# Sum-of-squares for the RMS norms moved from VectorE adds to PSUM accumulation on TensorE in the PLE and pool stages, with the PLE's PSUM banks reassigned

A Trainium2 kernel in Tile, reviewed for correctness before it was run.

## The reference

~~~python
import math
import jax, jax.numpy as jnp
from jax import lax
import numpy as np
D_MODEL = 1024
BATCH = 1
SEQ = 1024
DEPTH = 2
PLE_DIM = 256
N_EVEN = (DEPTH + 1) // 2
N_ODD = DEPTH // 2
S5_WIDTH = D_MODEL // 2
S5_GROUP = 16
S5_GROUPS = S5_WIDTH // S5_GROUP
S5_STATE = 64
SB_HEAD_DIM = 64
SB_HEADS = (D_MODEL // 2) // SB_HEAD_DIM
SB_WIDTH = SB_HEADS * SB_HEAD_DIM
MIX_WIDTH = S5_WIDTH + SB_WIDTH
IN_WIDTH = S5_WIDTH + 3 * SB_WIDTH
Q_BLOCK = 128
POOL_WINDOWS = (2, 4, 8, 16)
POOL_GROUP = D_MODEL // len(POOL_WINDOWS)
D_FF = 4 * D_MODEL
EPS = 1e-6
DT_MIN = 1e-3
DT_MAX = 1e-1
kernel_name = "hybrid_s5_stickbreak_pool_trunk"
def rms_norm(x, gain):
    xf = x.astype(jnp.float32)
    y = xf * lax.rsqrt(jnp.mean(xf * xf, axis=-1, keepdims=True) + EPS)
    return (y * gain.astype(jnp.float32)).astype(x.dtype)
def _cmul(ar, ai, br, bi):
    return ar * br - ai * bi, ar * bi + ai * br
def _s5_combine(earlier, later):
    a1r, a1i, b1r, b1i = earlier
    a2r, a2i, b2r, b2i = later
    ar, ai = _cmul(a2r, a2i, a1r, a1i)
    cr, ci = _cmul(a2r, a2i, b1r, b1i)
    return ar, ai, cr + b2r, ci + b2i
def s5_mixer(u, lam_re, lam_im, log_dt, b_re, b_im, c_re, c_im, d, w_glu):
    bsz, seqlen, _ = u.shape
    f32 = jnp.float32
    uf = u.astype(f32)
    ug = uf.reshape(bsz, seqlen, S5_GROUPS, S5_GROUP)
    lr = lam_re.astype(f32)
    li = lam_im.astype(f32)
    dt = jnp.exp(log_dt.astype(f32))[:, None]
    mag = jnp.exp(lr * dt)
    abar_r = mag * jnp.cos(li * dt)
    abar_i = mag * jnp.sin(li * dt)
    den = lr * lr + li * li
    nr = abar_r - 1.0
    ni = abar_i
    fr = (nr * lr + ni * li) / den
    fi = (ni * lr - nr * li) / den
    br = b_re.astype(f32)
    bi = b_im.astype(f32)
    bbar_r = fr[..., None] * br - fi[..., None] * bi
    bbar_i = fr[..., None] * bi + fi[..., None] * br
    bu_r = jnp.einsum('blgh,gph->blgp', ug, bbar_r)
    bu_i = jnp.einsum('blgh,gph->blgp', ug, bbar_i)
    a_r = jnp.broadcast_to(abar_r, bu_r.shape)
    a_i = jnp.broadcast_to(abar_i, bu_i.shape)
    _, _, x_r, x_i = lax.associative_scan(_s5_combine, (a_r, a_i, bu_r, bu_i), axis=1)
    y = (jnp.einsum('blgp,ghp->blgh', x_r, c_re.astype(f32))
         - jnp.einsum('blgp,ghp->blgh', x_i, c_im.astype(f32)))
    y = y.reshape(bsz, seqlen, S5_WIDTH) + d.astype(f32) * uf
    y = jax.nn.gelu(y)
    y = y * jax.nn.sigmoid(y @ w_glu.astype(f32))
    return y.astype(u.dtype)
def stick_breaking_attention(q, k, v):
    bsz, nh, seqlen, dh = q.shape
    n_blocks = seqlen // Q_BLOCK
    scale = dh ** -0.5
    qf = q.astype(jnp.float32)
    kf = k.astype(jnp.float32)
    q_blocks = qf.reshape(bsz, nh, n_blocks, Q_BLOCK, dh).transpose(2, 0, 1, 3, 4)
    key_pos = jnp.arange(seqlen)
    def one_block(args):
        qb, blk = args
        z = jnp.einsum('bhqd,bhkd->bhqk', qb, kf) * scale
        q_pos = blk * Q_BLOCK + jnp.arange(Q_BLOCK)
        causal = key_pos[None, :] < q_pos[:, None]
        log_beta = jax.nn.log_sigmoid(z)
        log_1m_beta = jnp.where(causal, jax.nn.log_sigmoid(-z), 0.0)
        tail = lax.cumsum(log_1m_beta, axis=3, reverse=True) - log_1m_beta
        w = jnp.where(causal, jnp.exp(log_beta + tail), 0.0)
        return jnp.einsum('bhqk,bhkd->bhqd', w.astype(v.dtype), v)
    out = lax.map(one_block, (q_blocks, jnp.arange(n_blocks)))
    return out.transpose(1, 2, 0, 3, 4).reshape(bsz, nh, seqlen, dh)
def causal_window_mean(x, window):
    seqlen = x.shape[1]
    cs = jnp.cumsum(x, axis=1)
    shifted = jnp.pad(cs, ((0, 0), (window, 0), (0, 0)))[:, :seqlen]
    count = jnp.minimum(jnp.arange(seqlen) + 1, window).astype(jnp.float32)
    return (cs - shifted) / count[None, :, None]
def pool_mixer(h, pool_w, pool_scale):
    bsz, seqlen, _ = h.shape
    hf = h.astype(jnp.float32)
    outs = []
    for g, window in enumerate(POOL_WINDOWS):
        xg = hf[..., g * POOL_GROUP:(g + 1) * POOL_GROUP]
        outs.append(causal_window_mean(xg, window) - xg)
    y = jnp.stack(outs, axis=2)
    y = jnp.einsum('blgc,gcd->blgd', y, pool_w.astype(jnp.float32))
    y = y.reshape(bsz, seqlen, D_MODEL) * pool_scale.astype(jnp.float32)
    return y.astype(h.dtype)
def even_mixer(h, ln, w_in, lam_re, lam_im, log_dt, b_re, b_im, c_re, c_im, d, w_glu,
               q_gain, k_gain, w_out):
    bsz, seqlen, _ = h.shape
    hn = rms_norm(h, ln)
    proj = hn @ w_in
    u = proj[..., :S5_WIDTH]
    q, k, v = jnp.split(proj[..., S5_WIDTH:], 3, axis=-1)
    to_heads = lambda t: t.reshape(bsz, seqlen, SB_HEADS, SB_HEAD_DIM).transpose(0, 2, 1, 3)
    q = rms_norm(to_heads(q), q_gain)
    k = rms_norm(to_heads(k), k_gain)
    v = to_heads(v)
    sb = stick_breaking_attention(q, k, v).transpose(0, 2, 1, 3).reshape(bsz, seqlen, SB_WIDTH)
    s5 = s5_mixer(u, lam_re, lam_im, log_dt, b_re, b_im, c_re, c_im, d, w_glu)
    mixed = jnp.concatenate([s5, sb.astype(s5.dtype)], axis=-1)
    return mixed @ w_out
def setup_inputs(seed: int = 0) -> dict:
    key = jax.random.key(seed)
    ks = jax.random.split(key, 32)
    f32 = jnp.float32
    nrm = lambda k, shape, scale: scale * jax.random.normal(k, shape, f32)
    gain = lambda k, shape: 1.0 + 0.01 * jax.random.normal(k, shape, f32)
    n = jnp.arange(S5_STATE, dtype=f32)
    return {
        'x': nrm(ks[0], (BATCH, SEQ, D_MODEL), 1.0),
        'p': nrm(ks[1], (DEPTH, BATCH, SEQ, PLE_DIM), 1.0),
        'ln_mix_even': gain(ks[2], (N_EVEN, D_MODEL)),
        'w_in_even': nrm(ks[3], (N_EVEN, D_MODEL, IN_WIDTH), D_MODEL ** -0.5),
        's5_lambda_re': -0.5 + nrm(ks[4], (N_EVEN, S5_GROUPS, S5_STATE), 0.01),
        's5_lambda_im': jnp.pi * n + nrm(ks[5], (N_EVEN, S5_GROUPS, S5_STATE), 0.01),
        's5_log_dt': jax.random.uniform(ks[6], (N_EVEN, S5_GROUPS), f32,
                                        math.log(DT_MIN), math.log(DT_MAX)),
        's5_b_re': nrm(ks[7], (N_EVEN, S5_GROUPS, S5_STATE, S5_GROUP), (2.0 * S5_GROUP) ** -0.5),
        's5_b_im': nrm(ks[8], (N_EVEN, S5_GROUPS, S5_STATE, S5_GROUP), (2.0 * S5_GROUP) ** -0.5),
        's5_c_re': nrm(ks[9], (N_EVEN, S5_GROUPS, S5_GROUP, S5_STATE), S5_STATE ** -0.5),
        's5_c_im': nrm(ks[10], (N_EVEN, S5_GROUPS, S5_GROUP, S5_STATE), S5_STATE ** -0.5),
        's5_d': nrm(ks[11], (N_EVEN, S5_WIDTH), 1.0),
        's5_w_glu': nrm(ks[12], (N_EVEN, S5_WIDTH, S5_WIDTH), S5_WIDTH ** -0.5),
        'sb_q_gain': gain(ks[13], (N_EVEN, SB_HEAD_DIM)),
        'sb_k_gain': gain(ks[14], (N_EVEN, SB_HEAD_DIM)),
        'w_out_even': nrm(ks[15], (N_EVEN, MIX_WIDTH, D_MODEL), MIX_WIDTH ** -0.5),
        'ln_mix_odd': gain(ks[16], (N_ODD, D_MODEL)),
        'pool_w': nrm(ks[17], (N_ODD, len(POOL_WINDOWS), POOL_GROUP, POOL_GROUP), POOL_GROUP ** -0.5),
        'pool_scale': gain(ks[18], (N_ODD, D_MODEL)),
        'ln_mlp': gain(ks[19], (DEPTH, D_MODEL)),
        'w_mlp_up': nrm(ks[20], (DEPTH, D_MODEL, D_FF), D_MODEL ** -0.5),
        'w_mlp_down': nrm(ks[21], (DEPTH, D_FF, D_MODEL), 0.5 * D_FF ** -0.5),
        'ln_ple': gain(ks[22], (DEPTH, D_MODEL)),
        'w_ple_gate': nrm(ks[23], (DEPTH, D_MODEL, D_MODEL), D_MODEL ** -0.5),
        'w_ple_up': nrm(ks[24], (DEPTH, PLE_DIM, D_MODEL), PLE_DIM ** -0.5),
    }
def reference(x, p, ln_mix_even, w_in_even, s5_lambda_re, s5_lambda_im, s5_log_dt,
              s5_b_re, s5_b_im, s5_c_re, s5_c_im, s5_d, s5_w_glu, sb_q_gain, sb_k_gain,
              w_out_even, ln_mix_odd, pool_w, pool_scale, ln_mlp, w_mlp_up, w_mlp_down,
              ln_ple, w_ple_gate, w_ple_up):
    h = x
    for i in range(DEPTH):
        j = i // 2
        if i % 2 == 0:
            h = h + even_mixer(h, ln_mix_even[j], w_in_even[j], s5_lambda_re[j], s5_lambda_im[j],
                               s5_log_dt[j], s5_b_re[j], s5_b_im[j], s5_c_re[j], s5_c_im[j],
                               s5_d[j], s5_w_glu[j], sb_q_gain[j], sb_k_gain[j], w_out_even[j])
        else:
            h = h + pool_mixer(rms_norm(h, ln_mix_odd[j]), pool_w[j], pool_scale[j])
        hn = rms_norm(h, ln_mlp[i])
        h = h + jnp.square(jax.nn.relu(hn @ w_mlp_up[i])) @ w_mlp_down[i]
        gate = jax.nn.sigmoid(rms_norm(h, ln_ple[i]) @ w_ple_gate[i])
        h = h + (p[i] @ w_ple_up[i]) * gate
    return h
_first_inputs = setup_inputs
def setup_inputs(seed=0):
    import zlib
    import numpy as np
    out = dict(_first_inputs(seed))
    spreads = {}
    factors = {'ln_mix_even': 8.0,
     's5_lambda_re': 8.0,
     's5_lambda_im': 2.906,
     's5_log_dt': 2.973,
     's5_b_re': 4.093,
     's5_b_im': 4.098,
     's5_c_re': 4.078,
     's5_c_im': 4.103,
     'sb_q_gain': 8.0,
     'sb_k_gain': 8.0,
     'ln_mix_odd': 8.0,
     'pool_scale': 8.0,
     'ln_mlp': 8.0,
     'ln_ple': 8.0}
    for name, (base, spread) in spreads.items():
        noise = np.random.default_rng([zlib.crc32(name.encode()), seed]).standard_normal(out[name].shape)
        drawn = base * np.exp(spread * noise) if base else spread * noise
        out[name] = __import__('jax').numpy.asarray(drawn.astype(out[name].dtype))
    for name, factor in factors.items():
        out[name] = (out[name] * factor).astype(out[name].dtype)
    return out
_narrow_inputs = setup_inputs
def setup_inputs(seed=0):
    out = dict(_narrow_inputs(seed))
    wider = {'p': 3.02,
     's5_lambda_re': 12.0,
     'ln_mix_odd': 7.88,
     'pool_scale': 7.99,
     'ln_mlp': 4.56,
     'ln_ple': 12.0,
     'w_ple_gate': 4.49,
     'w_ple_up': 3.01}
    for name, times in wider.items():
        mean = out[name].mean()
        out[name] = (mean + times * (out[name] - mean)).astype(out[name].dtype)
    return out
_drawn_inputs = setup_inputs
def setup_inputs(seed=0):
    import zlib
    import numpy as np
    out = dict(_drawn_inputs(seed))
    spreads = {}
    factors = {'s5_lambda_re': 200.0,
     's5_lambda_im': 30.76,
     's5_log_dt': 29.568,
     's5_b_re': 40.712,
     's5_b_im': 41.304,
     's5_c_re': 40.776,
     's5_c_im': 41.048}
    for name, (base, spread) in spreads.items():
        noise = np.random.default_rng([zlib.crc32(name.encode()), seed]).standard_normal(out[name].shape)
        drawn = base * np.exp(spread * noise) if base else spread * noise
        out[name] = __import__('jax').numpy.asarray(drawn.astype(out[name].dtype))
    for name, factor in factors.items():
        out[name] = (out[name] * factor).astype(out[name].dtype)
    return out
~~~

## The kernel before

This version passed the check below.

Parts that the change does not touch are left out, as marked.

~~~python
import itertools
import math
from contextlib import ExitStack
import numpy as np
import concourse.bass as bass
import concourse.tile as tile
from concourse import mybir
from concourse.masks import make_identity
F32 = mybir.dt.float32
F32R = mybir.dt.float32r
BF16 = mybir.dt.bfloat16
I32 = mybir.dt.int32
AF = mybir.ActivationFunctionType
ALU = mybir.AluOpType
PSUM = bass.MemoryType.PSUM
P = 128
SEQ = 1024
HT = 512
EPS = 1e-6
LN2_HI = 0.693359375
LN2_LO = -2.12194440e-4
PIO2_1 = 1.5703125
PIO2_2 = 4.837512969970703125e-4
PIO2_3 = 7.549789948768648e-8
MAGIC = 12582912.0
NEG = -1.0e30
CST, CST_N = {}, 0
# ... lines 28 to 30 left out
GAIN_N = 62
G_EVEN, G_ODD, G_POOL, G_MLP, G_PLE = 0, 8, 16, (24, 32), (40, 48)
class Kern:
    def __init__(self, ctx, tc, A):
        self.tc, self.nc, self.A = tc, tc.nc, A
        self.sb = ctx.enter_context(tc.tile_pool(name="sb", bufs=1))
        self.hi = ctx.enter_context(tc.tile_pool(name="hi", bufs=1))
        self.ps = ctx.enter_context(tc.tile_pool(name="ps", bufs=1, space=PSUM))
        self.bufs = dict(t2=3, acc=2, u=26, at=8, wq=4, r0=1, r1=1, wr=2, wh=8, mm=2, z=2, b=2, av=1, st=1)
        self.n = 0
    def t(self, shape, tag, dt=F32, name=None, bufs=None):
# ... lines 42 to 45 left out
        return pool.tile(shape, dt, tag=tag, name=f"{name or tag}_{self.n}", bufs=bufs)
# ... lines 47 to 50 left out
    def p(self, shape, tag, dt=F32):
        self.n += 1
        return self.ps.tile(shape, dt, tag=tag, name=f"{tag}_{self.n}", bufs=self.bufs[tag])
    def const(self, shape, name, dt=F32):
        return self.hi.tile(shape, dt, tag="c_" + name, name=name, bufs=1)
# ... lines 56 to 145 left out
    def s5_params(self):
# ... lines 147 to 166 left out
        S = self.s5_small
# ... lines 168 to 178 left out
        AR, AI = AR2[:, :, 0, :], AI2[:, :, 0, :]
# ... lines 180 to 285 left out
    def s5_pass(self, gt):
# ... lines 287 to 289 left out
        Y = self.Y[gt]
# ... lines 291 to 309 left out
        for m in range(4):
            for ri in range(2):
                nc.tensor.matmul(pk[0:32, m], self.BD[:, m, ri, :], ca[:, 2 * m + ri].rearrange("p j h -> p (j h)"),
                                 start=(ri == 0), stop=(ri == 1))
        nc.scalar.copy(out=kt, in_=pk[0:32])
# ... lines 315 to 318 left out
        M = self.a([P, 8, P], "M")
# ... lines 320 to 325 left out
        VT = self.t([P, 8, P], "wq", name="VT")
        for hb in range(2):
            pt = self.p([P, 4, P], "z")
            for i in range(4):
                nc.tensor.transpose(pt[:, i], vs[:, 4 * hb + i].rearrange("p r h -> p (r h)"), self.ident)
            nc.scalar.copy(out=VT[:, 4 * hb:4 * hb + 4], in_=pt)
        yield
        uT = self.t([P, 8, 8, 16], "wq", name="uT")
        for hb in range(2):
            pt = self.p([P, 4, P], "z")
            for i in range(4):
                nc.tensor.transpose(pt[:, i], Y[:, 4 * hb + i, :], self.ident)
            r1 = 7 - 4 * hb
            dst = uT[:, :, r1 - 3:r1 + 1, :][:, :, ::-1, :].rearrange("p g r h -> p r g h")
            nc.scalar.copy(out=dst, in_=pt.rearrange("p r (g h) -> p r g h", h=16))
        yield
        U = self.a([P, 8, P], "U")
        for hb in range(2):
            pt = self.p([P, 4, P], "z")
            for i in range(4):
                nc.tensor.transpose(pt[:, i], uT[:, 4 * hb + i].rearrange("p r h -> p (r h)"), self.ident)
            nc.scalar.copy(out=U[:, 4 * hb:4 * hb + 4], in_=pt)
        yield
        co, si = tab[:, 0], tab[:, 1]
        V = []
        for ri in range(2):
            pv = self.p([P, 4, P], "z")
            for gl in range(8):
                m, g2 = gl // 2, gl % 2
                nc.tensor.matmul(pv[64 * g2:64 * g2 + 64, m], VT[:, 2 * m + ri, 64 * g2:64 * g2 + 64], U[:, gl],
                                 start=True, stop=True)
            V.append(pv)
        yield
        tt = lambda e, o, a, b, op: e.tensor_tensor(out=o, in0=a, in1=b, op=op)
        W, S = (self.t([P, 2, 4, P], "wq", name=nm) for nm in "WS")
        for ri in range(2):
            a, b = W[:, 0], W[:, 1]
            tt(v, a, V[ri], co, ALU.mult)
            tt(v, b, V[1 - ri], si, ALU.mult)
            tt(v, a, a, b, ALU.add if ri == 0 else ALU.subtract)
            for m in range(4):
                v.tensor_tensor_scan(out=S[:, ri, m], data0=self.mag8[:, 4 * gt + m:4 * gt + m + 1].to_broadcast([P, P]),
                                     data1=a[:, m], initial=0.0, op0=ALU.mult, op1=ALU.add)
            yield
        X = self.a([P, 2, 4, P], "X")
        g.memset(X[:, :, :, 0:1], 0.0)
        n = P - 1
        for ri in range(2):
            o, b = X[:, ri, :, 1:], W[:, ri, :, 0:n]
            tt(v, o, S[:, ri, :, 0:n], co[:, :, 0:n], ALU.mult)
            tt(g, b, S[:, 1 - ri, :, 0:n], si[:, :, 0:n], ALU.mult)
            tt(v, o, o, b, ALU.subtract if ri == 0 else ALU.add)
            yield
        yT = self.t([P, 8, 8, 16], "wq", name="yT")
        for g2 in range(2):
            py = self.p([P, 4, P], "z")
            rows = slice(64 * g2, 64 * g2 + 64)
            for m in range(4):
                gl = 2 * m + g2
                nc.tensor.matmul(py[:, m], U[:, gl], M[:, gl], start=True, stop=False)
                for ri in range(2):
                    nc.tensor.matmul(py[:, m], X[rows, ri, m, :],
                                     ca[rows, 2 * m + ri].rearrange("p j h -> p (j h)"),
                                     start=False, stop=(ri == 1))
# ... lines 390 to 392 left out
        for hb in range(2):
            pt = self.p([P, 4, P], "z")
            for i in range(4):
                nc.tensor.transpose(pt[:, i], yT[:, 4 * hb + i].rearrange("p g h -> p (g h)"), self.ident)
            self.last_y = nc.scalar.copy(out=Y[:, 4 * hb:4 * hb + 4, :], in_=pt)
        yield
    def split(self, src, hi, lo, hi_eng="a", lo_eng="v"):
        nc = self.nc
        if hi_eng == "a":
            nc.scalar.copy(out=hi, in_=src)
        else:
            nc.vector.tensor_copy(out=hi, in_=src)
        e = nc.vector if lo_eng == "v" else nc.gpsimd
        e.tensor_tensor(out=lo, in0=src, in1=hi.bitcast(F32), op=ALU.subtract)
    def act(self, K, name, tag="u"):
        out = []
        for k in range(0, K, 2):
            tg = tag if isinstance(tag, str) else tag[k // 2]
            hi, lo = (self.t([P, 2, HT], tg, F32R, name + e) for e in "hl")
            out += [(hi[:, i, :], lo[:, i, :]) for i in range(2)]
        return out
    def wload(self, src, K, tags=("wr", "wh"), hi_eng="a"):
        raw = self.t([P, 1024], tags[0], name="wr")
        hi, lo = (self.t([P, 1024], tags[1], F32R, name="w") for _ in range(2))
        self.nc.sync.dma_start(out=raw, in_=src)
        self.split(raw, hi, lo, hi_eng)
        return tuple(t.rearrange("p (k n) -> p k n", k=K) for t in (hi, lo))
    def gemm(self, ps, w, m, x, first=True, last=True, turn=0, going=False):
        K = len(x)
        cs = slice(m * P, (m + 1) * P)
        for n in range(K):
            k = (n + turn) % K
            (wh, wl), (xh, xl) = (w[0][:, k, cs], w[1][:, k, cs]), x[k]
            for i, (a, b) in enumerate(((wh, xh), (wl, xh), (wh, xl))):
                self.nc.tensor.matmul(ps, a, b, start=(first and n == 0 and i == 0),
                                      stop=(last and n == K - 1 and i == 2), skip_group_check=going)
    def gemm_wide(self, ps, w, x):
        for k in range(8):
            xh, xl = x[k]
            for i in range(3):
                for p, (wh, wl) in zip(ps, w):
                    a, b = ((wh, xh), (wl, xh), (wh, xl))[i]
                    self.nc.tensor.matmul(p, a[:, k], b, start=(k == 0 and i == 0), stop=(k == 7 and i == 2))
    def norm_add(self, hf, x, add_eng):
        nc = self.nc
        if self.acc[hf] is None:
            self.acc[hf] = self.t([P, HT], "acc")
            nc.scalar.activation(out=self.acc[hf], in_=x, func=AF.Square)
        else:
            sq = self.t([P, HT], "t2", name="sq")
            nc.scalar.activation(out=sq, in_=x, func=AF.Square)
            e = nc.vector if add_eng == "v" else nc.gpsimd
            e.tensor_tensor(out=self.acc[hf], in0=self.acc[hf], in1=sq, op=ALU.add)
    def rsqrt(self, ps, n, out):
        nc, v = self.nc, self.nc.vector
        a = self.t([P, HT], "t2", name="ra")
        nc.scalar.activation(out=a, in_=ps, func=AF.Ln, bias=self.eps, scale=1.0 / n)
        nc.scalar.activation(out=out, in_=a, func=AF.Exp, scale=-0.5)
        nc.scalar.activation(out=a, in_=out, func=AF.Square)
        v.scalar_tensor_tensor(out=a, in0=ps, scalar=n * EPS, in1=a, op0=ALU.add, op1=ALU.mult)
        v.tensor_scalar(out=a, in0=a, scalar1=-0.5 / n, scalar2=1.5, op0=ALU.mult, op1=ALU.add)
        v.tensor_tensor(out=out, in0=out, in1=a, op=ALU.mult)
    def norm_end(self, hf):
        ps = self.p([P, HT], "st")
        self.nc.tensor.matmul(ps, self.ones, self.acc[hf], start=True, stop=True)
        self.r[hf] = self.t([P, HT], f"r{hf}")
        self.rsqrt(ps, 1024.0, self.r[hf])
    def order(self, ins, after):
        if after is not None:
            self.tc.add_manual_dep(ins.ins, after.ins.name, mybir.DependencyInfo(
                mybir.DependencyClass.NoSync, mybir.DependencyReason.DATA), reason="order")
    def gained(self, x, gcol, hi, lo):
        g = self.gain[:, gcol:gcol + 1]
        self.nc.scalar.activation(out=hi, in_=x, func=AF.Copy, scale=g)
        self.nc.vector.scalar_tensor_tensor(out=lo, in0=x, scalar=g, in1=hi.bitcast(F32), op0=ALU.mult, op1=ALU.subtract)
    def plain(self, hf, k, x, out):
        if self.open[hf] % 8 == 0:
            self.acc[hf] = None
        self.open[hf] += 1
        g = self.gain[:, G_PLE[1] + k:G_PLE[1] + k + 1]
        self.nc.scalar.activation(out=out, in_=x, func=AF.Copy, scale=g)
        self.norm_add(hf, x, "v")
    def final(self, hf, k, x, gcol, add_eng="v", tag="u"):
        if self.open[hf] % 8 == 0:
            self.acc[hf], self.xg[hf] = None, self.act(8, "xg", tag)
        self.open[hf] += 1
        self.gained(x, gcol + k, *self.xg[hf][k])
        self.norm_add(hf, x, add_eng)
    def load_x(self, hf, after=None):
        x = []
        for k in range(0, 8, 2):
            t = self.u([P, 2, HT], "x")
            self.order(self.nc.sync.dma_start(out=t, in_=self.A["x"][hf][:, k:k + 2, :]), after)
            x += [t[:, 0, :], t[:, 1, :]]
        return x
    def proj_u(self):
        nc = self.nc
        self.gain = self.const([P, GAIN_N], "gain")
        nc.sync.dma_start(out=self.gain[:, 0:60], in_=self.A["gain"])
        x = [[self.u([P, 2, HT], "x") for _ in range(4)] for hf in range(2)]
        load = lambda hf, k: nc.sync.dma_start(out=x[hf][k], in_=self.A["x"][hf][:, 2 * k:2 * k + 2, :])
        w = [[self.t([P, 1024], tag, dt) for tag, dt in (("wr", F32), ("at", F32R), ("at", F32R))] for _ in range(2)]
        def wpart(i, b):
            raw, hi, lo = (t[:, b * HT:(b + 1) * HT] for t in w[i])
            nc.sync.dma_start(out=raw, in_=self.A["w_in"][i][:, b * HT:(b + 1) * HT])
            self.split(raw, hi, lo)
        for k in range(4):
            if k == 0:
                for i in range(2):
                    nc.sync.dma_start(out=x[0][0][:, i, :], in_=self.A["x"][0][:, i, :])
                    self.final(0, i, x[0][0][:, i, :], G_EVEN, "g")
                    for j in range(2):
                        wpart(j, i)
                continue
            load(0, k)
            for i in range(2):
                self.final(0, 2 * k + i, x[0][k][:, i, :], G_EVEN, "g")
        w = [tuple(t.rearrange("p (k n) -> p k n", k=8) for t in hl[1:]) for hl in w]
        for j in (2, 3):
            w.append(self.wload(self.A["w_in"][j], 8, ("wr", ("at", "wq")[j - 2])))
        self.consts()
        for k in range(4):
            load(1, k)
        ps = [self.p([P, HT], tag) for tag in "zzbb"]
        self.gemm_wide(ps[0:2], w[0:2], self.xg[0])
        self.norm_end(0)
        self.gemm_wide(ps[2:4], w[2:4], self.xg[0])
        for k in range(8):
            self.final(1, k, x[1][k // 2][:, k % 2, :], G_EVEN, "v")
        for j in range(4):
            self.put_u(0, j, ps[j])
        for j in range(4):
            ps = self.p([P, HT], "mm")
            self.gemm(ps, w[j], 0, self.xg[1])
            if j == 0:
                self.norm_end(1)
            self.put_u(1, j, ps)
            yield
    def proj(self, hf, m0, put, ws):
        for j in range(4):
            ps = self.p([P, HT], "mm")
            self.gemm(ps, next(ws), 0, self.xg[hf])
            put(hf, j, ps)
            yield
    def ahead(self, n, loads):
        ready = [load() for load in loads[:n]]
        for i in range(len(loads)):
            yield ready.pop(0)
            if i + n < len(loads):
                ready.append(loads[i + n]())
    def put_u(self, hf, j, ps):
        sp = lambda x: x.rearrange("p (c t) -> p c t", t=8)
        self.nc.vector.tensor_tensor(out=self.Y[j][:, :, 64 * hf:64 * hf + 64].rearrange("p t c -> p c t"),
                                     in0=sp(ps), in1=sp(self.r[hf]), op=ALU.mult)
    def qk_dst(self, which, hf, j):
        return (self.k if which else self.q)[hf][j // 2][:, j % 2, :]
    def put_qk(self, which, hf, j, ps):
        nc, v = self.nc, self.nc.vector
        if j == 0:
            self.st = self.p([P, HT], "st")
        sq = self.t([P, HT], "t2", name="sq")
        d = self.qk_dst(which, hf, j)
        v.tensor_tensor(out=d, in0=ps, in1=self.r[hf], op=ALU.mult)
        nc.scalar.activation(out=sq, in_=d, func=AF.Square)
        nc.tensor.matmul(self.st[32 * j:32 * j + 32], self.sel, sq, start=True, stop=True)
        if j == 3:
            r = self.t([P, HT], "t2", name="rq")
            self.rsqrt(self.st, 64.0, r)
            hi, r4 = (self.t([P, HT], "acc", F32R, name="rq") for _ in range(2))
            nc.scalar.copy(out=hi, in_=r)
            v.scalar_tensor_tensor(out=r4, in0=hi.bitcast(F32), scalar=self.gain[:, 59:60], in1=r, op0=ALU.mult, op1=ALU.subtract)
            for i in range(4):
                pb = self.p([P, HT], "b")
                nc.tensor.matmul(pb, self.selT[32 * i:32 * i + 4], r4[32 * i:32 * i + 4], start=True, stop=True)
                d = self.qk_dst(which, hf, i)
                v.scalar_tensor_tensor(out=d, in0=d, scalar=self.qg[:, which:which + 1], in1=pb, op0=ALU.mult, op1=ALU.mult)
    def put_v(self, hf, j, ps):
# ... lines 570 to 573 left out
        for i in range(4):
            nc.tensor.transpose(pt[:, i], t[:, i * P:(i + 1) * P], self.ident)
        nc.scalar.copy(out=self.v[2 * hf + j // 2][:, :, j % 2 * P:j % 2 * P + P], in_=pt)
    def attention(self):
# ... lines 578 to 581 left out
        state = {}
        banks = itertools.cycle("z"), itertools.cycle(("z", "z", "st"))
        def scores(unit):
            hf, pair, i, hs = unit
            N = (4 * hf + i + 1) * P
            zs, na = (self.a([P, SEQ], nm)[:, 0:len(hs) * N] for nm in ("zs", "na"))
            rz = self.t([P, SEQ], "wq", name="rz")[:, 0:len(hs) * N]
            for b0 in range(0, N, HT):
                b1 = min(N, b0 + HT)
                last = b1 == N
                pzs = [self.p([P, HT], next(banks[hf])) for _ in hs]
                for pz, o in zip(pzs, hs):
                    rows = slice(64 * o, 64 * o + 64)
                    nc.tensor.matmul(pz[:, 0:b1 - b0], self.q[hf][pair // 2][rows, pair % 2, i * P:(i + 1) * P],
                                     self.k[b0 // HT][pair // 2][rows, pair % 2, 0:b1 - b0], start=True, stop=not last)
                for n, pz in enumerate(pzs):
                    if last:
                        nc.tensor.matmul(pz[:, b1 - b0 - P:b1 - b0], self.identb, self.maskb, start=False, stop=True)
                    nc.scalar.copy(out=zs[:, n * N + b0:n * N + b1], in_=pz[:, 0:b1 - b0])
            v.tensor_single_scalar(out=na.bitcast(I32), in_=zs.bitcast(I32), scalar=-2147483648, op=ALU.bitwise_or)
            v.tensor_single_scalar(out=rz, in_=zs, scalar=0.0, op=ALU.max)
            state[unit] = zs, na, rz, N
        def softplus(unit):
            zs, na, rz, N = state[unit]
            nc.scalar.activation(out=na, in_=na, func=AF.Exp)
            nc.scalar.activation(out=na, in_=na, func=AF.Ln, bias=1.0)
            for n in range(len(unit[3])):
                rev = slice((n + 1) * N - 1, n * N - 1 if n else None, -1)
                v.tensor_tensor_scan(out=rz[:, rev], data0=na[:, rev], data1=rz[:, rev], initial=0.0, op0=ALU.add, op1=ALU.add)
        def weights(unit):
            zs, na, rz, N = state[unit]
            v.tensor_tensor(out=zs, in0=zs, in1=rz, op=ALU.subtract)
            nc.scalar.activation(out=zs, in_=zs, func=AF.Exp)
        def turned(unit):
            zs, wT, _, N = state[unit]
            n_all = len(unit[3]) * N // P
            for k0 in range(0, n_all, 4):
                k1 = min(n_all, k0 + 4)
                pt = self.p([P, HT], "b")
                for kb in range(k0, k1):
                    nc.tensor.transpose(pt[:, (kb - k0) * P:(kb - k0 + 1) * P], zs[:, kb * P:(kb + 1) * P], self.ident)
                v.tensor_copy(out=wT[:, k0 * P:k1 * P], in_=pt[:, 0:(k1 - k0) * P])
        def values(unit):
# ... lines 625 to 628 left out
            if i == 0:
                self.avp = self.p([P, HT], "av")
                if pair % 2 == 0:
                    self.av[hf] += self.act(2, "av")
            wT = [state.pop((hf, pair, i, x))[1] for x in (((0, 1),) if hs == (0, 1) else ((0,), (1,)))]
            for kb in range(nk):
                for o in range(2):
# ... lines 636 to 680 left out
    def w_out(self, part, hf, mix, h, tag="wh"):
        for n in range(8):
# ... lines 683 to 689 left out
            yield
    def mlp(self, i, f, halves, h, tag="at"):
        nc, v = self.nc, self.nc.vector
        load = lambda m: self.wload(self.A["w_up"][i, 4 * f + m], 8)
# ... lines 694 to 722 left out
    def order7(self, i, f, nm, h, xq):
        A, H = self.A, {}
# ... lines 725 to 733 left out
        H = {}
        U = dict(order=(1, 2, 5, 6, 7, 3, 4), src=up, K=4, T=nm, prep=self.prep_x, X=xq, put=self.put_up, H=H, nm=nm)
        D = dict(order=(1, 5, 6, 7, 3, 4, 2), src=down, K=nm, T=4, prep=self.prep_h, H=H, put=self.put_down, h=h, nm=nm)
# ... lines 737 to 810 left out
    def prep_h(self, ph, n):
        H = ph["H"]
# ... lines 813 to 825 left out
    def put_up(self, ph, n, t, ps):
        nc, v = self.nc, self.nc.vector
        H = ph["H"]
# ... lines 829 to 849 left out
    def gate(self, ph, n, part, x, bank):
        nc, v = self.nc, self.nc.vector
        H = ph["H"]
# ... lines 853 to 872 left out
        def put(t, ps):
# ... lines 874 to 888 left out
            if done:
                m, hf = 4 * done[0] + t, 1 - done[1]
                y, hk = tile(*done, t), ph["h"][hf][m]
                for cs in (slice(0, HT),) if (n, t) != (4, 3) else (slice(0, 256), slice(256, HT)):
                    tt = lambda o, a, b, op: v.tensor_tensor(out=o[:, cs], in0=a[:, cs], in1=b[:, cs], op=op)
                    if n == 4:
                        tt(y, y, ps, ALU.subtract)
                    tt(y, y, self.r[hf], ALU.mult)
                    nc.scalar.activation(out=y[:, cs], in_=y[:, cs], func=AF.Sigmoid)
                    tt(y, y, pu[t], ALU.mult)
                    if n == 4 and t < 3:
                        self.comb(hk, hk, y, ALU.add)
                    else:
                        tt(hk, hk, y, ALU.add)
                    nc.sync.dma_start(out=self.A["out"][m, :, hf * HT + cs.start:hf * HT + cs.stop], in_=hk[:, cs])
        if done:
            fetch()
# ... lines 906 to 925 left out
    def put_down(self, ph, n, t, ps):
# ... lines 927 to 929 left out
        self.nc.vector.tensor_tensor(out=x, in0=x, in1=ps, op=op)
    BANKS7 = ("z", "z", "b", "b"), ("mm", "mm", "av", "st")
    FREE7 = {"up": {7: ((0, 0),), 3: ((1, 0), (0, 1)), 4: ((1, 1),)}, "down": {7: ((0, 0),), 3: ((1, 0),), 4: ((1, 1),), 2: ((0, 1),)}}
    def seven(self, phases, after=lambda ph, n: None):
        jobs = [(p, n) for p in range(len(phases)) for n in phases[p]["order"]]
        turn = itertools.count()
        chain = {}
        def prep(p, n):
            ph = phases[p]
            x = ph["prep"](ph, n)
            w = ph.get("prep_w", self.prep_w)(ph, n)
            if "gate" not in ph and p + 1 < len(phases):
                self.load7(phases[p + 1], *self.FREE7["up" if ph["order"][1] == 2 else "down"].get(n, ()))
            return w, x
        def banks(p, n, T):
            which = {1: 0, 6: 0, 7: 0, 4: 0, 5: 1, 3: 1, 2: 2}[n]
            if n in (1, 5, 2):
                tags = self.BANKS7[(p + min(which, 1)) % 2]
                chain[which] = [self.p([P, HT], tag) for tag in (tags[2:] if T == 2 and n == 2 else tags[:T])]
            return chain[which]
        ready = prep(*jobs[0])
        for at, (p, n) in enumerate(jobs):
            (w, x), ph = ready, phases[p]
            if at + 1 < len(jobs):
                ready = prep(*jobs[at + 1])
            kk = ph["K"] // len(w)
            views = [tuple(y.rearrange("p (k n) -> p k n", k=kk) for y in hl) for hl in w]
            part = lambda k: tuple(y[:, k % kk:k % kk + 1, :] for y in views[k // kk])
            if "gate" in ph:
                tags = sum(self.BANKS7, ())
                ph["gate"](ph, n, part, x, lambda: self.p([P, HT], tags[next(turn) % 8]))
            else:
                for t, ps in enumerate(banks(p, n, ph["T"])):
                    for k in range(ph["K"]):
                        self.gemm(ps, part(k), t, [x[k]], k == 0 and n in (1, 5, 2), k == ph["K"] - 1, going=True)
                    ph["put"](ph, n, t, ps)
            after(p, n)
            yield
    def mlp_rest(self, i, h, xq):
# ... lines 969 to 972 left out
        def after(p, n):
# ... lines 974 to 979 left out
            if n in (7, 3, 4, 2):
                hf, k0 = {7: (0, 4), 3: (0, 0), 4: (1, 4), 2: (1, 0)}[n]
                for k in range(k0, k0 + 4):
                    self.final(hf, k, h[hf][k], G_PLE[i])
            if n == 3:
                self.ple_split()
# ... lines 986 to 998 left out
        gx = [None] * 4
        mark = len(phases) - 1
        if i == 1:
            phases.append(dict(src={(a, b): [self.A["w_gate"][1, 4 * a + 2 * b + j] for j in range(2)]
                                    for a in range(2) for b in range(2)},
                               order=(3, 2, 1, 5, 6, 7, 4), K=4, T=4, prep=self.prep_x_gate, prep_w=self.prep_w_gate, X=gx, gate=self.gate, H={},
                               nm=4, h=h))
        yield from self.seven(phases, after)
    def raws(self, hf):
        x = []
        for k in range(0, 8, 2):
            t = self.u([P, 2, HT], "X")
            for e in range(2):
                hi, lo = self.xg[hf][k + e]
                self.comb(t[:, e, :], hi.bitcast(F32), lo.bitcast(F32), ALU.add)
            self.comb(t, t, self.r[hf].unsqueeze(1).to_broadcast([P, 2, HT]), ALU.mult)
            x.append(t)
        return x[:2], x[2:]
    def mlp_all(self, i, h):
        solo = self.mlp(i, 0, (1,), h)
        xq = []
        self.phases = self.order7(i, 2, 4, h, xq)
        self.load7(self.phases[0], (0, 0), (1, 0))
        x12, x22 = self.raws(0)
        self.load7(self.phases[0], (0, 1))
        run(steps(solo, 4))
        x11, x21 = self.raws(1)
        for a, b, c in zip(x12, x22, x11):
            self.comb(a, a, b, ALU.subtract)
            self.comb(a, a, c, ALU.subtract)
        xq += [x11, x21, x22, x12]
        run(steps(solo, 4))
        run(solo)
        self.load7(self.phases[0], (1, 1))
        run(self.mlp_rest(i, h, xq))
    def ple_load(self, i):
        load = lambda tag, src: (self.t([P, 1024], tag, name="pl"), src)
        self.early = [load("wq", self.A["p"][i, 0]), load("wq", self.A["w_pu"][i, 0]), load("wq", self.A["w_gate"][i, 0]),
                      load("wq", self.A["p"][i, 1])]
        for t, src in self.early:
            self.nc.sync.dma_start(out=t, in_=src)
    def ple_split(self):
        out = []
        for (raw, _), tag in zip(self.early, ("at", "wh", "wh", "at")):
            hi, lo = (self.t([P, 1024], tag, F32R, name="pl") for _ in range(2))
            self.split(raw, hi, lo)
            out.append((hi, lo))
        for hf in range(2):
            self.pt[hf] = [tuple(x[:, k * HT:(k + 1) * HT] for x in out[3 * hf]) for k in range(2)]
        v = lambda hl, K: tuple(t.rearrange("p (k n) -> p k n", k=K) for t in hl)
        self.early = v(out[1], 2), v(out[2], 8)
    def ple(self, i, halves, h):
        nc, v = self.nc, self.nc.vector
        A = self.A
        jobs = [(m, hf) for m in range(8) for hf in halves]
        early, self.early = self.early or (None, None), None
        wu = {0: early[0] or self.wload(A["w_pu"][i, 0], 2)}
        w = {0: early[1] or self.wload(A["w_gate"][i, 0], 8)}
        ups, depth, x = [], 4, list(self.xg)
        def up(at):
            if at < len(jobs):
                m, hf = jobs[at]
                if m // 4 not in wu:
                    wu[1] = self.wload(A["w_pu"][i, 1], 2)
                ups.append(self.p([P, HT], "zb"[at // 2 % 2]))
                self.gemm(ups[at], wu[m // 4], m % 4, self.pt[hf])
        for at in range(depth):
            up(at)
        for at, (m, hf) in enumerate(jobs):
            if m + 1 not in w and m < 7:
                w[m + 1] = self.wload(A["w_gate"][i, m + 1], 8)
            hk = h[hf][m]
            ps = self.p([P, HT], "mm")
            self.gemm(ps, w[m], 0, x[hf], turn=4)
            if self.r[hf] is None:
                self.preload()
                self.norm_end(hf)
            sg = self.t([P, HT], "t2", name="sg")
            v.tensor_tensor(out=sg, in0=ps, in1=self.r[hf], op=ALU.mult)
            self.last_act = nc.scalar.activation(out=sg, in_=sg, func=AF.Sigmoid)
            v.tensor_tensor(out=sg, in0=sg, in1=ups[at], op=ALU.mult)
            v.tensor_tensor(out=hk, in0=hk, in1=sg, op=ALU.add)
            up(at + depth)
            if i == 1:
                nc.sync.dma_start(out=A["out"][m, :, hf * HT:(hf + 1) * HT], in_=hk)
            else:
                self.final(hf, m, hk, G_ODD, "v", ("at", "at", "u", "u"))
            yield
        for hf in halves:
            self.r[hf] = None
    def pool(self, hf, h):
        nc, v, g = self.nc, self.nc.vector, self.nc.gpsimd
        xg = self.xg[hf]
        self.preload()
        add = lambda e, o, a, b: e.tensor_tensor(out=o, in0=a, in1=b, op=ALU.add)
        win = {}
        def start(m):
            gi = m // 2
            ps = self.p([P, HT], "av")
            if m % 4 == 0:
                self.pw = self.wload(self.A["pool_w"][m // 4], 4)
            wt = [t[:, 2 * (gi % 2):2 * (gi % 2) + 2] for t in self.pw]
            self.gemm(ps, wt, m % 2, xg[2 * gi:2 * gi + 2])
            if m == 0:
                self.norm_end(hf)
            z, nx = (self.t([P, 16 + HT], "wq", name=nm) for nm in ("pz", "win"))
            if hf == 0:
                g.memset(z[:, 0:16], 0.0)
            else:
                nc.scalar.copy(out=z[:, 0:16], in_=self.halo[:, m, :])
            v.scalar_tensor_tensor(out=z[:, 16:], in0=ps, scalar=self.gain[:, G_POOL + m:G_POOL + m + 1], in1=self.r[hf],
                                   op0=ALU.mult, op1=ALU.mult)
            if gi == 0:
                add(v, nx[:, 16:], z[:, 16:], z[:, 15:15 + HT])
            else:
                w = 2 << gi
                first = 0.0
                if hf == 1:
                    first = self.tail[:, m:m + 1]
                v.tensor_tensor_scan(out=nx[:, 16:], data0=z[:, 16:], data1=z[:, 16 - w:16 + HT - w], initial=first,
                                     op0=ALU.add, op1=ALU.subtract)
            if hf == 0:
                nc.scalar.copy(out=self.halo[:, m, :], in_=z[:, HT:])
                if gi:
                    nc.scalar.copy(out=self.tail[:, m:m + 1], in_=nx[:, 15 + HT:])
            v.tensor_tensor(out=h[m], in0=h[m], in1=z[:, 16:], op=ALU.subtract)
            win[m] = nx, z
        def finish(m):
            gi = m // 2
            cur, _ = win.pop(m)
            if hf == 0:
                v.tensor_tensor(out=cur[:, 16:32], in0=cur[:, 16:32], in1=self.corr[:, gi, :], op=ALU.mult)
            v.scalar_tensor_tensor(out=h[m], in0=cur[:, 16:], scalar=0.5 / (1 << gi), in1=h[m], op0=ALU.mult, op1=ALU.add)
            self.final(hf, m, h[m], G_MLP[1])
        start(0)
        for m in range(8):
            if m < 7:
                start(m + 1)
            finish(m)
            yield
        self.r[hf] = None
    def preload(self):
        load = lambda: self.nc.scalar.preload_act_table_set("natural_log_exp_and_others")
        if self.last_act is None:
            return load()
        with self.tc.issue_after(self.last_act.ins):
            load()
    def build(self):
        nc, v = self.nc, self.nc.vector
        self.acc, self.av, self.pair_end, self.last_act = {}, {}, {}, None
        self.open, self.held = [0, 0], {}
        self.xg, self.r, self.pt = [None, None], [None, None], [None, None]
        self.preload()
        self.Y = [self.u([P, 8, P], "Y") for _ in range(4)]
        s5 = chain(self.s5_params(), *(self.s5_pass(gt) for gt in range(4)))
        self.k, self.q, self.v = [[], []], [[], []], []
        ws = self.ahead(2, [lambda c=c: self.wload(self.A["w_in"][c], 8) for _ in range(2)
                            for c in (8, 9, 10, 11, 12, 13, 14, 15, 4, 5, 6, 7)])
        def kvq(hf):
            self.k[hf] = [self.u([P, 2, HT], "k") for _ in range(2)]
            yield from self.proj(hf, 8, lambda *a: self.put_qk(1, *a), ws)
            self.v += [self.u([P, 4, 2 * P], "v") for _ in range(2)]
            yield from self.proj(hf, 12, self.put_v, ws)
            self.q[hf] = [self.u([P, 2, HT], "q") for _ in range(2)]
            yield from self.proj(hf, 4, lambda *a: self.put_qk(0, *a), ws)
        att = self.attention()
        h = [None, None]
        kv = chain(self.proj_u(), kvq(0), kvq(1))
        weave(steps(kv, 20), s5, 2.6)
        run(s5)
        weave(kv, att, 4.05)
        self.r = [None, None]
        weave(self.glu(), att, 3.08)
        run(steps(att, 10))
        for hf in range(2):
            h[hf] = self.load_x(hf)
            weave(self.out_s5(hf, h[hf]), att, 0.97)
        weave(self.w_out(1, 0, self.av[0], h[0]), att, 6.3)
        solo = self.mlp(0, 0, (0,), h, "wh")
        weave(steps(solo, 9), att, 5.94)
        run(att)
        run(self.w_out(1, 1, self.av[1], h[1], "wq"))
        run(solo)
        self.mlp_all(0, h)
        self.halo = self.ident.rearrange("p (m t) -> p m t", t=16)
        self.tail = self.identb.bitcast(F32)[:, 0:8]
        self.corr = self.maskb.bitcast(F32).rearrange("p (g t) -> p g t", t=16)
        nc.sync.dma_start(out=self.maskb.bitcast(F32), in_=self.A["corr"])
        run(self.ple(0, (0,), h))
        ple_b = self.ple(0, (1,), h)
        run(steps(ple_b, 1))
        pool = self.pool(0, h[0])
        weave(ple_b, pool, 1.5)
        run(pool)
        solo = self.mlp(1, 0, (0,), h, "at")
        run(steps(solo, 1))
        pool = self.pool(1, h[1])
# ... lines 1196 to 1207 left out
def weaving(main, bg, rate):
    due = 0.0
    for at in main:
        due += rate
        while due >= 1.0:
            next(bg, None)
            due -= 1.0
        yield at
def weave(main, bg, rate):
    run(weaving(main, bg, rate))
def _layout(inp):
# ... lines 1219 to 1221 left out
    A = {}
# ... lines 1223 to 1238 left out
    A["pool_w"] = c(f["pool_w"][0].reshape(2, 2, 2, P, 256).transpose(0, 3, 1, 2, 4).reshape(2, P, 1024))
    st = lambda a: a.reshape(16, 2, 64, -1).transpose(1, 2, 0, 3).reshape(P, -1)
    ld = np.broadcast_to(f["s5_log_dt"][0][:, None], (32, 64))
    A["s5par"] = c(np.concatenate([st(f["s5_lambda_re"][0]), st(f["s5_lambda_im"][0]), st(ld)], 1))
    A["s5b"] = c(np.stack([st(f["s5_b_re"][0]), st(f["s5_b_im"][0])], 1).reshape(P, 2, 16, 16))
    A["s5c"] = c(np.stack([st(f[n][0].transpose(0, 2, 1)) for n in ("s5_c_re", "s5_c_im")], 1).reshape(P, 2, 16, 16))
    A["d32"] = c(f["s5_d"][0].reshape(16, 32).T)
    two = lambda a: np.concatenate([a, a])[:, None]
# ... lines 1247 to 1261 left out
    A["mask"] = np.where(i[None, :] < i[:, None], 0.0, NEG).astype(np.float32)
    corr = np.ones((4, 16), np.float32)
    for g in range(4):
        w = 2 << g
# ... lines 1266 to 1269 left out
def kernel(**inputs):
# ... lines 1271 to 1274 left out
    for name, a in _layout(inputs).items():
        arrays["in_" + name] = a
        A[name] = nc.dram_tensor("in_" + name, a.shape, mybir.dt.from_np(a.dtype), kind="ExternalInput").ap()
    A["out"] = nc.dram_tensor("out_h", (8, P, SEQ), F32, kind="ExternalOutput").ap()
# ... lines 1279 to 1285 left out
~~~

## The change

The norms after the first PLE and after the pool summed their squares in SBUF with one VectorE add per tile. This version feeds each squared tile to a ones-matmul that accumulates in a PSUM bank, `st` for half 0 and `b` for half 1, so `norm_end` finds the total already summed over partitions. A short queue (`self.squares`) holds each matmul back two steps so that TensorE does not wait for the newest square. To free a `b` bank, the PLE's up-projections now run two deep on `z` alone.

~~~diff
--- before.py
+++ after.py
@@ -434,16 +434,30 @@
                     a, b = ((wh, xh), (wl, xh), (wh, xl))[i]
                     self.nc.tensor.matmul(p, a[:, k], b, start=(k == 0 and i == 0), stop=(k == 7 and i == 2))
     def norm_add(self, hf, x, add_eng):
         nc = self.nc
+        if add_eng == "p":
+            return self.norm_pe(hf, x)
         if self.acc[hf] is None:
             self.acc[hf] = self.t([P, HT], "acc")
             nc.scalar.activation(out=self.acc[hf], in_=x, func=AF.Square)
         else:
             sq = self.t([P, HT], "t2", name="sq")
             nc.scalar.activation(out=sq, in_=x, func=AF.Square)
             e = nc.vector if add_eng == "v" else nc.gpsimd
             e.tensor_tensor(out=self.acc[hf], in0=self.acc[hf], in1=sq, op=ALU.add)
+    def norm_pe(self, hf, x):
+        if self.acc[hf] is None:
+            self.acc[hf] = [self.p([P, HT], ("st", "b")[hf]), 0]
+        self.norm_flush(1)
+        sq = self.t([P, HT], "acc", name="sq")
+        self.nc.scalar.activation(out=sq, in_=x, func=AF.Square)
+        self.squares.append((self.acc[hf], sq))
+    def norm_flush(self, left=0):
+        while len(self.squares) > left:
+            acc, sq = self.squares.pop(0)
+            self.nc.tensor.matmul(acc[0], self.ones, sq, start=(acc[1] == 0), stop=(acc[1] == 7), skip_group_check=True)
+            acc[1] += 1
     def rsqrt(self, ps, n, out):
         nc, v = self.nc, self.nc.vector
         a = self.t([P, HT], "t2", name="ra")
         nc.scalar.activation(out=a, in_=ps, func=AF.Ln, bias=self.eps, scale=1.0 / n)
@@ -452,10 +466,14 @@
         v.scalar_tensor_tensor(out=a, in0=ps, scalar=n * EPS, in1=a, op0=ALU.add, op1=ALU.mult)
         v.tensor_scalar(out=a, in0=a, scalar1=-0.5 / n, scalar2=1.5, op0=ALU.mult, op1=ALU.add)
         v.tensor_tensor(out=out, in0=out, in1=a, op=ALU.mult)
     def norm_end(self, hf):
-        ps = self.p([P, HT], "st")
-        self.nc.tensor.matmul(ps, self.ones, self.acc[hf], start=True, stop=True)
+        if isinstance(self.acc[hf], list):
+            self.norm_flush()
+            ps = self.acc[hf][0]
+        else:
+            ps = self.p([P, HT], "st")
+            self.nc.tensor.matmul(ps, self.ones, self.acc[hf], start=True, stop=True)
         self.r[hf] = self.t([P, HT], f"r{hf}")
         self.rsqrt(ps, 1024.0, self.r[hf])
     def order(self, ins, after):
         if after is not None:
@@ -1053,15 +1071,15 @@
         jobs = [(m, hf) for m in range(8) for hf in halves]
         early, self.early = self.early or (None, None), None
         wu = {0: early[0] or self.wload(A["w_pu"][i, 0], 2)}
         w = {0: early[1] or self.wload(A["w_gate"][i, 0], 8)}
-        ups, depth, x = [], 4, list(self.xg)
+        ups, depth, x = [], 2, list(self.xg)
         def up(at):
             if at < len(jobs):
                 m, hf = jobs[at]
                 if m // 4 not in wu:
                     wu[1] = self.wload(A["w_pu"][i, 1], 2)
-                ups.append(self.p([P, HT], "zb"[at // 2 % 2]))
+                ups.append(self.p([P, HT], "z"))
                 self.gemm(ups[at], wu[m // 4], m % 4, self.pt[hf])
         for at in range(depth):
             up(at)
         for at, (m, hf) in enumerate(jobs):
@@ -1081,9 +1099,9 @@
             up(at + depth)
             if i == 1:
                 nc.sync.dma_start(out=A["out"][m, :, hf * HT:(hf + 1) * HT], in_=hk)
             else:
-                self.final(hf, m, hk, G_ODD, "v", ("at", "at", "u", "u"))
+                self.final(hf, m, hk, G_ODD, "p", ("at", "at", "u", "u"))
             yield
         for hf in halves:
             self.r[hf] = None
     def pool(self, hf, h):
@@ -1128,9 +1146,9 @@
             cur, _ = win.pop(m)
             if hf == 0:
                 v.tensor_tensor(out=cur[:, 16:32], in0=cur[:, 16:32], in1=self.corr[:, gi, :], op=ALU.mult)
             v.scalar_tensor_tensor(out=h[m], in0=cur[:, 16:], scalar=0.5 / (1 << gi), in1=h[m], op0=ALU.mult, op1=ALU.add)
-            self.final(hf, m, h[m], G_MLP[1])
+            self.final(hf, m, h[m], G_MLP[1], "p")
         start(0)
         for m in range(8):
             if m < 7:
                 start(m + 1)
@@ -1145,9 +1163,9 @@
             load()
     def build(self):
         nc, v = self.nc, self.nc.vector
         self.acc, self.av, self.pair_end, self.last_act = {}, {}, {}, None
-        self.open, self.held = [0, 0], {}
+        self.open, self.held, self.squares = [0, 0], {}, []
         self.xg, self.r, self.pt = [None, None], [None, None], [None, None]
         self.preload()
         self.Y = [self.u([P, 8, P], "Y") for _ in range(4)]
         s5 = chain(self.s5_params(), *(self.s5_pass(gt) for gt in range(4)))
~~~

## The check

The check is the build for the chip, then a run in the instruction-level simulator with its race detector on. The run must end, and the outputs must be finite and agree with the reference within bounds. The ways it can end:

A. it passes
B. a data race: two accesses to the same memory (SBUF, PSUM or DRAM) that nothing orders, a PSUM bank conflict among them
C. a semaphore race: a wait that different increments can meet, or an increment or clear that is not ordered with a wait and can change what the wait sees
D. deadlock or hang: instructions wait on each other for ever, whether the build finds the cycle, the simulator stops, or the run times out
E. NaN or inf turns up in an output or on the way
F. wrong values: finite, but they differ from the reference by more than the check allows
G. a read of memory that was never written or still holds another tile's data, or an access out of bounds
H. the build refuses the kernel: no space, an operand or instruction that the hardware rules do not allow, or a check of the builder such as low-precision accumulation
I. the chip stops the program with an error

## The review, before the run

**Bank budget.** The PSUM tags are mm=2, z=2, b=2, av=1 and st=1, which is eight banks. A long-lived accumulator in `st` takes the only `st` slot from its first matmul to the last read in `rsqrt`.

**Life of the half-0 accumulator (least trusted).**
- `run(self.ple(0, (0,), h))` calls `final(0, m, ..., "p")` eight times.
- The first call allocates `self.p([P, HT], ("st", "b")[hf])`; name this tile A.
- `norm_flush(1)` runs before each append, so after eight calls six matmuls are emitted and two squares are queued.
- A is read only by `norm_end(0)`, inside `start(0)` of `pool(0)`.

Between those points comes `run(steps(ple_b, 1))`. Its first job reaches `if self.r[hf] is None: ... self.norm_end(hf)` for half 1. `self.acc[1]` was last filled by `self.final(hf, k, h[hf][k], G_PLE[i])` in `mlp_rest`, with the default engine "v". It is therefore an SBUF tile, and `norm_end` takes the else branch: `ps = self.p([P, HT], "st")`. Name this tile B.

**Can B wait for A?** B's first write needs A released, so it needs `rsqrt(A)` from the pool. Reordering would have to move that `rsqrt` ahead of B.
- `rsqrt` starts by writing `a = self.t([P, HT], "t2", name="ra")`.
- Code order of first writes in `t2` is: `ra` for B, `sg` of ple_b jobs 0 and 1, then `ra` for A. `weave` runs a second ple_b step before the first pool step.
- First writes within a tag keep code order, so A's `ra` comes after B's `ra`.
- B's `ra` is written by the Ln that reads B. The two `sg` tiles need `self.r[1]`, which also comes from B.

The cycle is: B waits for A's slot, A's release waits for `ra`(A), `ra`(A) waits for `ra`(B), and `ra`(B) waits for B. Three `t2` slots do not help, because the order is what blocks. The old code had no such cycle: each `st` tile of these norms was written and read inside one `norm_end`. Placing half 0 on `b` and half 1 on `st` would avoid this crossing.

The one unseen link is that `self.r[1]` is None on entry to ple_b. The MLP's factor cannot serve the PLE norm, and `ple` has its own `preload` and `norm_end`, so this is very likely.

**Square tiles.** `acc` has two slots, and the MLP's `acc[1]` holds one until B's matmul. The half-0 squares pass through the other slot. Each waits for its predecessor's matmul, which does not depend on the later square. This is slow but has no cycle of its own.

**Queue across halves.** Entries carry their own `[tile, count]` list, so a flush from the other half updates the right bank and counter. The start flag goes with count 0 and the stop flag with count 7. `norm_end` drains everything before reading.

**Accumulation bits.** As the Trainium skill's PSUM page states, a group's first matmul clears the bits of its whole bank over the quadrants it writes. Each accumulator owns a full [128, 512] fp32 bank, so no other group is disturbed.

**Up-projections.** Depth 2 on `z` with two slots is consistent: `up(at + depth)` comes after the read of `ups[at]`.

**Numerics and operands.** The fp32 ones-matmul over fp32 squares matches the earlier one, with eight passes summed in PSUM. Shapes and `skip_group_check` are in order.

**Races.** Dependencies run through tiles and Tile derives the semaphores. No manual synchronisation was added.

**Later `b` use.** Pool(1)'s accumulator holds one `b` bank into the next MLP, whose `BANKS7` wants two. That needs `norm_end(1)` first; part of that code is not shown, and it adds some further deadlock risk.

A 17%, B 1%, C 1%, D 74%, E 1%, F 2%, G 2%, H 2%, I 0%

Forecast: D.

## The result

The version deadlocked.

~~~text
DeadlockException: Deadlock detected!
Tile st_1719_10152 (needed by I-10153, InstMatmult from kernel.py::475) is waiting for a slot of tag 'st' of pool 'ps' (bufs=1); all of that tag's slots are held by st_1658_9770.
Tile z_1723_10167 (needed by I-10168, InstMatmult from kernel.py::427) is waiting for a slot of tag 'z' of pool 'ps' (bufs=2); all of that tag's slots are held by z_1713_10106, z_1714_10113.
Tile w_1768_10333 (needed by I-10336, InstTensorCopy from kernel.py::402) is waiting for a slot of tag 'wh' of pool 'sb' (bufs=8); all of that tag's slots are held by w_1708_10095, w_1709_10096, w_1735_10189, w_1736_10190, w_1743_10239, w_1744_10240, w_1763_10297, w_1764_10298.
Tile av_1749_10267 (needed by I-10268, InstMatmult from kernel.py::427) is waiting for a slot of tag 'av' of pool 'ps' (bufs=1); all of that tag's slots are held by av_1741_10237.
Tile mm_1765_10302 (needed by I-10303, InstMatmult from kernel.py::427) is waiting for a slot of tag 'mm' of pool 'ps' (bufs=2); all of that tag's slots are held by mm_1718_10126, mm_1737_10194.
Tile wr_1788_10442 (needed by I-10445, InstDMACopy from kernel.py::417) is waiting for a slot of tag 'wr' of pool 'hi' (bufs=2); all of that tag's slots are held by wr_1767_10332, wr_1780_10393.
If the tiles on a line above must be live at the same time, raise bufs= for their tag or give some of them another tag.
  line 1297, in kernel: with tile.TileContext(nc) as tc:
~~~

## The repair

A later version passed the same check. Against the failing version:

~~~diff
--- before.py
+++ after.py
@@ -460,24 +460,24 @@
     def rsqrt(self, ps, n, out):
         nc, v = self.nc, self.nc.vector
         a = self.t([P, HT], "t2", name="ra")
         nc.scalar.activation(out=a, in_=ps, func=AF.Ln, bias=self.eps, scale=1.0 / n)
         nc.scalar.activation(out=out, in_=a, func=AF.Exp, scale=-0.5)
         nc.scalar.activation(out=a, in_=out, func=AF.Square)
         v.scalar_tensor_tensor(out=a, in0=ps, scalar=n * EPS, in1=a, op0=ALU.add, op1=ALU.mult)
         v.tensor_scalar(out=a, in0=a, scalar1=-0.5 / n, scalar2=1.5, op0=ALU.mult, op1=ALU.add)
         v.tensor_tensor(out=out, in0=out, in1=a, op=ALU.mult)
-    def norm_end(self, hf):
+    def norm_end(self, hf, bank="st"):
         if isinstance(self.acc[hf], list):
             self.norm_flush()
             ps = self.acc[hf][0]
         else:
-            ps = self.p([P, HT], "st")
+            ps = self.p([P, HT], bank)
             self.nc.tensor.matmul(ps, self.ones, self.acc[hf], start=True, stop=True)
         self.r[hf] = self.t([P, HT], f"r{hf}")
         self.rsqrt(ps, 1024.0, self.r[hf])
     def order(self, ins, after):
         if after is not None:
             self.tc.add_manual_dep(ins.ins, after.ins.name, mybir.DependencyInfo(
                 mybir.DependencyClass.NoSync, mybir.DependencyReason.DATA), reason="order")
     def gained(self, x, gcol, hi, lo):
         g = self.gain[:, gcol:gcol + 1]
@@ -1084,19 +1084,19 @@
             up(at)
         for at, (m, hf) in enumerate(jobs):
             if m + 1 not in w and m < 7:
                 w[m + 1] = self.wload(A["w_gate"][i, m + 1], 8)
             hk = h[hf][m]
             ps = self.p([P, HT], "mm")
             self.gemm(ps, w[m], 0, x[hf], turn=4)
             if self.r[hf] is None:
                 self.preload()
-                self.norm_end(hf)
+                self.norm_end(hf, ("st", "b")[hf])
             sg = self.t([P, HT], "t2", name="sg")
             v.tensor_tensor(out=sg, in0=ps, in1=self.r[hf], op=ALU.mult)
             self.last_act = nc.scalar.activation(out=sg, in_=sg, func=AF.Sigmoid)
             v.tensor_tensor(out=sg, in0=sg, in1=ups[at], op=ALU.mult)
             v.tensor_tensor(out=hk, in0=hk, in1=sg, op=ALU.add)
             up(at + depth)
             if i == 1:
                 nc.sync.dma_start(out=A["out"][m, :, hf * HT:(hf + 1) * HT], in_=hk)
             else:
~~~

## Which parts matter

Each of these was run through the same check:

- only the part of the repair at lines 469 to 469 (from `def norm_end(self, hf):`) of the failing version: deadlocked, as before
- the repair without its part at lines 474 to 474 (from `ps = self.p([P, HT], "st")`) of the failing version: deadlocked, as before
- the repair without its part at lines 1093 to 1093 (from `self.norm_end(hf)`) of the failing version: deadlocked, as before

## Why

**The fault.** Two changed lines make a single-slot bank long-lived: `self.acc[hf] = [self.p([P, HT], ("st", "b")[hf]), 0]` and `self.final(hf, m, hk, G_ODD, "p", ...)`. Half 0's sum of squares now sits in the only `st` slot. It lasts from its first matmul, in the third trip of `run(self.ple(0, (0,), h))`, until `rsqrt` reads it in `start(0)` of `pool(0)`. Between the two, `run(steps(ple_b, 1))` calls `norm_end(1)`. `self.acc[1]` is still the MLP's SBUF sum, so the else branch takes `ps = self.p([P, HT], "st")`.

**Holder, then waiter.** The name counters fix both tiles, if each tile call takes one number.
- Second PLE, first trip: `wu[0]` and `w[0]` take 1707–1712, `up(0)` and `up(1)` take z_1713 and z_1714, and the load of `w[1]` takes 1715–1717. Then come mm_1718 and `norm_end`'s st_1719. Next are `r1` 1720, `ra` 1721, `sg` 1722 and `up(2)`'s z_1723.
- First PLE: counting back from 1707 over its trips 7 to 1 gives 3, 6, 7, 7, 7, 10 and 7 tiles. That puts trip 0's last square at 1659, and the accumulator just before it at st_1658.

So st_1658 is half 0's accumulator and comes first in code. st_1719 is the later tile, wanted by the else-branch matmul at line 475, and it waits.

**Why the holder never lets go.** Counting on, `ple_b`'s second trip has `sg` at 1738. `pool(0)` then takes av_1741, the weights 1742–1744, `r0` 1745 and its own `ra` at 1746. That `ra` is `t2`, the tag of 1721, 1722 and 1738. Tiles of one tag are first written in code order, so `ra` 1746 must follow them. `ra` 1721 is written by the Ln that reads st_1719, and both `sg` tiles need `self.r[1]`, which comes from it. Thus st_1719 waits for st_1658, whose release waits for the pool's `rsqrt`, which stands behind st_1719's own `rsqrt`.

**The other lines of the message.** z_1723 waits for z_1713 and z_1714, whose readers need the missing `self.r[1]`. av_1749 is `start(1)`, waiting for av_1741, whose reader needs the missing `self.r[0]`. The `wh`, `mm` and `wr` lines are consistent with work backed up behind these.

**The repair.** It acts as one unit: the `bank` parameter, its use in `self.p([P, HT], bank)`, and the call `self.norm_end(hf, ("st", "b")[hf])`. Half 1's one-shot total moves to `b`, which `depth` 2 on `z` has left free here. B and half 1's new accumulator fit its two slots. The total no longer waits for st_1658, so `self.r[1]`, `ple_b` and then the pool's `rsqrt` proceed. The signature alone deadlocked, and so did the repair without the body line or without the call. In each case the tile is still `st`. The whole repair removes the wait itself, and the later version passed the whole check.

The tool's hint to raise `bufs=` has no free bank behind it: 2+2+2+1+1 already uses all eight. The two-step `self.squares` queue is not needed for the cycle, since the accumulator is read only in the pool anyway (not run).

**Not settled.** The message does not print the `t2` link; it follows from the ordering rule. `pool`'s `preload`, issued after the sigmoid of `ple_b`'s second trip, may add a second path to the same stop.

## On a chip

Nothing reaches the chip, because the build finds the cycle and emits no program. If both tiles shared the bank without a wait, the one-shot matmul with `start=True` would overwrite half 0's partial sums, and half 0's last two squares, queued behind it in code, would be added to half 1's total. That rests on the code and on the Trainium skill's PSUM page (first matmul of a group clears and overwrites); it is not run.

## The review in hindsight

The review named the cause and the letter. The deciding step was to follow the accumulator past the function that creates it, to its only reader, and to ask what else takes `st` in between: `norm_end(1)` through the else branch.

It then asked whether a reordering could rescue the schedule, and closed that with the `t2` order: "`ra` for B, `sg` of ple_b jobs 0 and 1, then `ra` for A". The tile numbers bear that order out (1721, 1722, 1738, 1746). Its one open link, that `self.r[1]` is None on entry, is confirmed by the failing matmul at line 475.

Its suggested cure, swapping the halves' banks, was not run. The repair kept the banks and moved the one-shot total to `b`. Its leftover worry about half 1's accumulator on `b` in the next MLP did not come true: the repaired version keeps that accumulator on `b` and passes.

## What to carry to other kernels

When a short-lived PSUM tile becomes an accumulator, list every other user of its tag between its first write and its last read in the woven code order. With one slot, a single such user deadlocks if the accumulator's last reader stands behind that user's results. Check that ordering through other tags too, since first writes of one tag keep code order and spare slots in that tag do not help. A helper with a fixed tag, such as `norm_end`, has to be checked at each call site.
